# A change to a kernel

A Trainium2 kernel in raw Bass. Each change is traced through the code before it is run; then its result is given, and at the end why.

## The inputs

From the reference program:

~~~python
D_MODEL = 1024
BATCH = 1
SEQ = 1024
DEPTH = 1
GRID_W = 64
CTX_LEN = 256
CHUNK = 64
EPS = 1e-6
NEG_BIG = -1e30
ML_HEADS = 4
ML_QK = D_MODEL // 8
ML_V = D_MODEL // 4
GLA_HEADS = 4
GLA_QK = D_MODEL // 8
GLA_V = D_MODEL // 4
GLA_RANK = 16
GLA_TAU = 16.0
CONV_K = 3
N_GROUPS = 4
EXPERTS_PER_GROUP = 4
N_EXPERTS = N_GROUPS * EXPERTS_PER_GROUP
TOP_K = 2
D_EXPERT = D_MODEL // 2
MOE_BLOCK = 128
ML_QK_W = ML_HEADS * ML_QK
ML_V_W = ML_HEADS * ML_V
GLA_QK_W = GLA_HEADS * GLA_QK
GLA_V_W = GLA_HEADS * GLA_V
IN_SIZES = (ML_QK_W, ML_QK_W, ML_V_W, ML_V_W, 4 * ML_HEADS,
            GLA_QK_W, GLA_QK_W, GLA_V_W, GLA_V_W, 2 * GLA_RANK,
            D_MODEL, D_MODEL)
IN_WIDTH = sum(IN_SIZES)
kernel_name = 'hybrid_mlstm_gla_hmoe_dit'
_drawn_inputs = setup_inputs
def setup_inputs(seed: int = 0) -> dict:
    key = jax.random.key(seed)
    ks = jax.random.split(key, 26)
    def nrm(k, shape, scale):
        return jax.random.normal(k, shape, jnp.float32) * scale
    L = DEPTH
    d = D_MODEL
    inv = d ** -0.5
    gate_offset = jnp.array([0.0, 3.0], jnp.float32)[None, None, :, None]
    return {
        'x': nrm(ks[0], (BATCH, SEQ, d), 1.0),
        'c': nrm(ks[1], (BATCH, d), 1.0),
        'ctx': nrm(ks[2], (BATCH, CTX_LEN, d), 1.0),
        'c_ctx': nrm(ks[3], (d,), 1.0),
        'w_mod': nrm(ks[4], (L, d, 6 * d), 0.5 * inv),
        'b_mod': nrm(ks[5], (L, 6 * d), 0.01),
        'g_norm1': 1.0 + nrm(ks[6], (L, d), 0.1),
        'w_in': nrm(ks[7], (L, d, IN_WIDTH), inv),
        'ml_conv': nrm(ks[8], (L, CONV_K, CONV_K, 2 * ML_QK_W), 1.0 / CONV_K),
        'ml_conv_b': nrm(ks[9], (L, 2 * ML_QK_W), 0.01),
        'b_mgate': (nrm(ks[10], (L, 2, 2, ML_HEADS), 0.1) + gate_offset).reshape(L, 4 * ML_HEADS),
        'ml_norm': 1.0 + nrm(ks[11], (L, ML_V_W), 0.1),
        'gla_w2': nrm(ks[12], (L, 2, GLA_RANK, GLA_QK_W), GLA_RANK ** -0.5),
        'gla_b2': nrm(ks[13], (L, 2, GLA_QK_W), 0.01),
        'gla_norm': 1.0 + nrm(ks[14], (L, GLA_V_W), 0.1),
        'w_proj_m': nrm(ks[15], (L, ML_V_W, d), ML_V_W ** -0.5),
        'w_proj_g': nrm(ks[16], (L, GLA_V_W, d), GLA_V_W ** -0.5),
        'w_out': nrm(ks[17], (L, d, d), inv),
        'g_norm2': 1.0 + nrm(ks[18], (L, d), 0.1),
        'w_grp': nrm(ks[19], (L, d, N_GROUPS), inv),
        'b_grp': nrm(ks[20], (L, N_GROUPS), 0.01),
        'w_rexp': nrm(ks[21], (L, d, N_EXPERTS), inv),
        'b_rexp': nrm(ks[22], (L, N_EXPERTS), 0.01),
        'w_up': nrm(ks[23], (L, N_EXPERTS, d, 2 * D_EXPERT), inv),
        'w_down': nrm(ks[24], (L, N_EXPERTS, D_EXPERT, d), D_EXPERT ** -0.5),
        'g_final': 1.0 + nrm(ks[25], (d,), 0.1),
    }
def setup_inputs(seed=0):
    import zlib
    import numpy as np
    out = dict(_drawn_inputs(seed))
    spreads = {}
    factors = {'ctx': 4.483,
     'c_ctx': 6.714,
     'b_mod': 4.567,
     'ml_conv_b': 23.532,
     'ml_norm': 4.913,
     'gla_w2': 2.827,
     'gla_b2': 27.295,
     'gla_norm': 4.153,
     'b_grp': 36.402,
     'b_rexp': 33.886}
    for name, (base, spread) in spreads.items():
        noise = np.random.default_rng([zlib.crc32(name.encode()), seed]).standard_normal(out[name].shape)
        drawn = base * np.exp(spread * noise) if base else spread * noise
        out[name] = __import__('jax').numpy.asarray(drawn.astype(out[name].dtype))
    for name, factor in factors.items():
        out[name] = (out[name] * factor).astype(out[name].dtype)
    return out
~~~

## The kernel

This version passes the check below. Parts that the changes do not touch are left out, as marked.

~~~python
from contextlib import ExitStack
import concourse.bass as bass
from concourse import mybir
F32 = mybir.dt.float32
F32R = mybir.dt.float32r
I32 = mybir.dt.int32
ALU = mybir.AluOpType
ACT = mybir.ActivationFunctionType
AX = mybir.AxisListType
P = 128
D = 1024
KD = D // P
SEQ = 1024
CTX = 256
T = CTX + SEQ
NT = T // P
NC = CTX // P
# ... lines 18 to 21 left out
DK = 128
DV = 256
RANK = 16
TAU = 16.0
EPS = 1e-6
NEG_BIG = -1e30
LEVELS = 7
# ... lines 29 to 45 left out
def constants(nc, m, sem, w):
    with ExitStack() as ctx:
# ... lines 48 to 52 left out
        turned = sem("vec_turned")
# ... lines 54 to 100 left out
        def _(pe):
# ... lines 102 to 106 left out
            last.then_inc(turned, 1)
        @block.vector
        def _(dve):
            dve.wait_ge(turned, 1)
            dve.tensor_copy(m.vec[:, :, :], ps[:, :].rearrange("p (k n) -> p k n", k=KD)).then_inc(moved, 1)
            dve.wait_ge(moved, 1)
def modulation(nc, m, sem, w):
    GM = 6 * D // COLS
    with ExitStack() as ctx:
# ... lines 116 to 121 left out
        first = sb("mod_first", [2, P])
# ... lines 123 to 201 left out
        def _(dve):
            dve.wait_ge(bias_loaded, 32)
            with dve.Fori(0, GM // 2) as i:
                for j in range(2):
                    dve.wait_ge(rows_done, 2 * i + j + 1)
                    dve.tensor_tensor(row[:, j, :], rows_ps[j][:, :],
                                      bias[:, bass.ds((2 * i + j) * COLS, COLS)], ALU.add).then_inc(row_ready, 1)
# ... lines 209 to 213 left out
def norm_in(nc, m, sem, w):
    with ExitStack() as ctx:
# ... lines 216 to 222 left out
        stat, xn_ready, turned, moved = (sem(f"nin_{n}") for n in
# ... lines 224 to 226 left out
        def _(sp):
            def load(src, pair, tile):
                for j in range(2):
                    if not isinstance(pair, int):
                        sp.wait_ge(xn_ready, 2 * pair + j - 1)
                    sp.dma_start(xt[:, j, :], src[bass.ds((tile + j) * P, P), :]).then_inc(x_loaded[j], 16)
# ... lines 233 to 236 left out
        def _(act):
            def normalise(i):
                for j in range(2):
# ... lines 240 to 243 left out
                    act.activation(st[:, j, 1:2], st[:, j, 0:1], ACT.Ln, bias=m.eps[:, 0:1], scale=1.0 / D).then_inc(stat, 1)
                    act.wait_ge(stat, 3 * n + 2)
                    act.activation(st[:, j, 2:3], st[:, j, 1:2], ACT.Exp, scale=-0.5).then_inc(stat, 1)
                    act.wait_ge(stat, 3 * n + 3)
                    if not isinstance(i, int):
                        act.wait_ge(turned, n - 1)
                    act.activation(xn[:, j, :], xt[:, j, :], ACT.Copy, scale=st[:, j, 2:3]).then_inc(xn_ready, 1)
# ... lines 251 to 254 left out
        def _(pe):
            def turn(i):
                for j in range(2):
# ... lines 258 to 262 left out
                    last.then_inc(turned, 1)
# ... lines 264 to 267 left out
        def _(dve):
            def leave(i, stream):
                for j in range(2):
                    dve.wait_ge(turned, 2 * i + j + 1)
# ... lines 272 to 279 left out
            dve.wait_ge(moved, NT)
def project_qk(nc, m, sem, w):
    LAT, C0 = SEQ, SEQ
    IW = GRID_W + 2
    with ExitStack() as ctx:
# ... lines 285 to 305 left out
        def _(sp):
            def load(i, mixer, is_k, first):
                for j in range(2):
                    if first > 0:
                        sp.wait_ge(made, 2 * i + j - 1)
                    col = (2 * i + j) * P + (QG - 2 * COLS if mixer else QM)
                    sp.dma_start(wt[:, j, :, :], wsrc[:, :, bass.ds(col, P)]).then_inc(w_loaded[j], 16)
# ... lines 313 to 336 left out
        def _(dve):
            dve.wait_ge(cleared, 2)
            def convolve(i, mixer, is_k, first):
                if mixer:
                    return
                for j in range(2):
# ... lines 343 to 360 left out
                    for o, src, tp, start in taps:
                        wcol = m.vec[:, bass.ds(n, 1), tp:tp + 1].rearrange("p a b -> p (a b)")
# ... lines 363 to 374 left out
        def _(act):
            def finish(i, mixer, is_k, first):
                for j in range(2):
# ... lines 378 to 380 left out
                    if not mixer:
                        act.wait_ge(conv, n + 1)
                        t0, t1 = (0, T) if is_k else (CTX, T)
                        act.activation(dst[:, bass.ds(ch, 1), :].rearrange("p a t -> p (a t)"), acc[:, j, t0:t1],
                                       ACT.Silu, bias=m.vec[:, bass.ds(n, 1), CONV_B:CONV_B + 1]
                                       .rearrange("p a b -> p (a b)")).then_inc(done, 1)
                    else:
                        act.wait_ge(made, n + 1)
                        scale = 1.0 if is_k else float(DK) ** -0.5
                        off = CTX if is_k else 0
                        ins = act.activation(dst[:, bass.ds(ch, 1), off:off + SEQ].rearrange("p a t -> p (a t)"),
                                             ps[j][:, 0:LAT], ACT.Copy, scale=scale)
                        if is_k:
                            ins = act.activation(dst[:, bass.ds(ch, 1), 0:CTX].rearrange("p a t -> p (a t)"),
# ... lines 395 to 399 left out
def project_small(nc, m, sem, w):
    with ExitStack() as ctx:
# ... lines 402 to 410 left out
        def _(pool):
            pool.memset(wt[:, :, :], 0.0).then_inc(cleared, 1)
            pool.memset(bias[:, :], 0.0).then_inc(cleared, 1)
            pool.memset(m.w2[:, :, :], 0.0).then_inc(cleared, 1)
        @block.sync
        def _(sp):
# ... lines 417 to 423 left out
            for d in range(2):
                sp.dma_start(m.w2[16:32, d, :], w["gla_w2"][0, d]).then_inc(bias_loaded, 16)
# ... lines 426 to 441 left out
        def _(dve):
            dve.wait_ge(done, 2)
            for d in range(2):
                dve.tensor_copy(m.lr[:, d, :], ps[32 * d:32 * d + 32, 0:T]).then_inc(done, 1)
def split_h(nc, m, sem, w):
    with ExitStack() as ctx:
        split_hi, split_lo, stored = (sem(f"sh_{n}") for n in ("hi", "lo", "stored"))
# ... lines 449 to 458 left out
        def _(dve):
            for k in range(KD):
                dve.wait_ge(split_hi, k + 1)
                dve.tensor_tensor(m.h_lo[:, k, :], m.h_t[:, k, :], m.h_hi[:, k, :].bitcast(F32), ALU.subtract)\
# ... lines 463 to 472 left out
def project_rows(nc, m, sem, w, name, tiles, plan):
    PS = 4
    with ExitStack() as ctx:
# ... lines 476 to 490 left out
        def each(eng, body):
            at = 0
            for col, step, n, func, dst in plan:
                if n == 1:
                    body(at, 0, col, step, func, dst)
                else:
                    with eng.Fori(0, n) as i:
                        body(at + i, i, col, step, func, dst)
                at += n
        @block.sync
        def _(sp):
            def load(r, i, col, step, func, dst):
                for j in range(2):
                    if j or not (isinstance(r, int) and r == 0):
                        sp.wait_ge(lo_done, 2 * r + j)
                    sp.dma_start(raw[:, :, :], wsrc[:, :, bass.ds(col + step * i + COLS * j, COLS)])\
                        .then_inc(w_loaded, 16)
            each(sp, load)
        @block.tensor
        def _(pe):
            def multiply(r, i, col, step, func, dst):
                for j in range(2):
                    pe.wait_ge(lo_done, 2 * r + j + 1)
                    for q, t in enumerate(tiles):
                        n = per * r + nt * j + q
                        s = (nt * j + q) % PS
                        if not (isinstance(n, int) and n < PS):
# ... lines 518 to 526 left out
        def _(dve):
            def split(r, i, col, step, func, dst):
                for j in range(2):
                    dve.wait_ge(w_loaded, 32 * r + 16 * j + 16)
                    if not (isinstance(r, int) and r == 0):
# ... lines 532 to 534 left out
                    dve.tensor_tensor(w_lo[:, j, :, :], raw[:, :, :], w_hi[:, j, :, :].bitcast(F32), ALU.subtract)\
# ... lines 536 to 538 left out
        def _(act):
            def move(r, i, col, step, func, dst):
                for j in range(2):
                    for q in range(nt):
# ... lines 543 to 545 left out
                        if not (isinstance(n, int) and n < PS):
# ... lines 547 to 550 left out
        def _(pool):
            def store(r, i, col, step, func, dst):
                for j in range(2):
                    for q in range(nt):
# ... lines 555 to 557 left out
                        rows = dst[bass.ds(i, 1), q * P:(q + 1) * P, j * COLS:(j + 1) * COLS]
# ... lines 559 to 562 left out
def project_values(nc, m, sem, w):
    project_rows(nc, m, sem, w, "val", list(range(NT)), [(VM, 0, 1, ACT.Copy, m.vals[0:1]), (VG, 0, 1, ACT.Copy, m.vals[1:2])])
def project_gates(nc, m, sem, w):
    project_rows(nc, m, sem, w, "og", list(range(NC, NT)),
                 [(OM, 0, 1, ACT.Sigmoid, m.gates[0:1]), (RG, 0, 1, ACT.Silu, m.gates[1:2]),
                  (MGM, MGG - MGM, 2, ACT.Sigmoid, m.gates[2:4])])
def gate_rows(nc, m, sem, w):
    R = GATE_ROWS
    with ExitStack() as ctx:
# ... lines 572 to 578 left out
        prev = sb("gr_prev", [R, NT])
        end = sb("gr_end", [R, NT])
        dec = sb("gr_dec", [R, NT])
        cols = [ctx.enter_context(nc.psum_tensor(f"gr_cols{q}", [P, NT, GATE_ROWS], F32)) for q in range(3)]
        decps = ctx.enter_context(nc.psum_tensor("gr_decps", [P, 2 * HEADS, NT], F32))
        step, actd, turned, moved = (sem(f"gr_{n}") for n in ("step", "act_step", "turned", "moved"))
# ... lines 585 to 587 left out
        across = lambda a: a[:, :].rearrange("p (c a) -> p c a", a=1).to_broadcast([R, NT, P])
        @block.scalar
        def _(act):
# ... lines 591 to 596 left out
            then(act.activation(tmp[:, :], tmp[:, :], ACT.Exp, scale=-1.0))
            then(act.activation(tmp[:, :], tmp[:, :], ACT.Ln, bias=1.0))
            act.wait_ge(step, 13)
            then(act.activation(emt[:, :], mx[:, :], ACT.Exp, scale=-1.0))
            act.wait_ge(step, 18)
            then(act.activation(m.w_inter[:, :], m.w_inter[:, :], ACT.Exp))
            then(act.activation(wsrc[:, :], wsrc[:, :], ACT.Exp))
            then(act.activation(dec[:, :], dec[:, :], ACT.Exp))
        @block.vector
        def _(dve):
# ... lines 607 to 614 left out
            then(dve.scalar_tensor_tensor(out=lf[:, :], in0=m.gate_f[:, :], scalar=0.0, in1=tmp[:, :],
                                          op0=ALU.min, op1=ALU.subtract))
# ... lines 617 to 630 left out
            then(dve.tensor_copy(prev[FW, 1:NT], mv[FW, 0:NT - 1, P - 1]))
            then(dve.tensor_copy(prev[BW, 0:NC - 1], mv[BW, 1:NC, 0]))
            then(dve.tensor_copy(prev[BW, NT - 1:NT], mv[BW, 0:1, 0]))
            then(dve.tensor_copy(prev[BW, NC:NT - 1], mv[BW, NC + 1:NT, 0]))
            then(dve.tensor_tensor(m.gate_g[:, :], m.gate_i[:, :], b[:, :], ALU.subtract))
            then(dve.tensor_tensor(m.neg_m[:, :], b[:, :], mx[:, :], ALU.subtract))
            then(dve.tensor_tensor(chunks(m.w_inter), chunks(m.neg_m), across(prev), ALU.add))
            then(dve.memset(end[:, :], 0.0))
            nv = chunks(m.neg_m)
            then(dve.tensor_copy(end[FW, :], nv[FW, :, P - 1]))
            dve.tensor_copy(end[BW, :], nv[BW, :, 0]).then_inc(moved, 1)
            dve.wait_ge(moved, 5)
            dve.tensor_tensor(chunks(wsrc), chunks(m.gate_g), across(end), ALU.add).then_inc(step, 1)
            dve.tensor_tensor(dec[:, :], end[:, :], prev[:, :], ALU.add).then_inc(step, 1)
            dve.wait_ge(turned, 1)
# ... lines 646 to 651 left out
        def _(pe):
            pe.wait_ge(actd, 7)
            pe.wait_ge(step, 18)
            for q, src in enumerate((m.gate_g, wsrc, emt)):
                for c in range(NT):
                    pe.transpose(cols[q][:, c, :], src[:, c * P:(c + 1) * P], m.ident[0:R, 0:R])
            for r in range(2 * HEADS):
                last = pe.matmul(decps[:, r, :], m.row_of[:, r, :], dec[:, :], start=True, stop=True)
            last.then_inc(turned, 1)
def mlstm_scan(nc, m, sem, w):
    SC = float(DK) ** -0.5
    with ExitStack() as ctx:
        sb = lambda n, s: ctx.enter_context(nc.sbuf_tensor(n, s, F32))
        bank = lambda n, k=1: ctx.enter_context(nc.psum_tensor(n, [P, k * 512], F32))
# ... lines 666 to 687 left out
        def steps(eng, body):
            for d in range(2):
                body(d, 0, (0, NC - 1)[d], d, False)
            for d in range(2):
                body(2 + d, 1, (1, NC - 2)[d], d, False)
            with eng.Fori(NC, NT) as i:
                back = i * -1 + (NT - 1 + NC)
                for d in range(2):
                    body(2 * i + d, i, back if d else i, d, True)
        assert NC == 2
        @block.sync
        def _(sp):
            def load(u, i, c, d, out):
                if not (isinstance(i, int) and i == 0):
                    sp.wait_ge(state_made, u - 1)
                sp.dma_start(v[:, d, :], m.vals[0, bass.ds(c * P, P), :]).then_inc(v_loaded[d], 16)
            steps(sp, load)
# ... lines 705 to 708 left out
        def _(pool):
# ... lines 710 to 712 left out
            def mask(u, i, c, d, out):
                if out:
                    n = u - 2 * NC
# ... lines 716 to 723 left out
        def _(act):
            def stage(u, i, c, d, out):
                if not (isinstance(i, int) and i == 0):
                    act.wait_ge(keys_t, u - 1)
                act.activation(ks[:, d, :, :], m.km[:, :, bass.ds(c * P, P)], ACT.Copy, scale=SC).then_inc(k_ready, 1)
                if out:
                    n = u - 2 * NC
                    act.wait_ge(masked, n + 1)
                    act.activation(expo[:, d, :, :], expo[:, d, :, :], ACT.Exp).then_inc(exp_ready, 1)
            steps(act, stage)
        @block.tensor
        def _(pe):
            def chunk(u, i, c, d, out):
                n = u - 2 * NC
                after_first = not (isinstance(u, int) and u == 0)
                tok = bass.ds(c * P, P)
                if out:
# ... lines 741 to 745 left out
                    for h in range(HEADS):
                        last = pe.matmul(s_ps[:, h * P:(h + 1) * P], ks[:, d, h, :],
                                         m.qm[:, h, bass.ds(c * P - CTX, P)], start=True, stop=True)
# ... lines 749 to 751 left out
                    for h in range(HEADS):
                        last = pe.matmul(m_ps[:, h * P:(h + 1) * P], m.row_of[:, HEADS * d + h, :],
                                         m.neg_m[:, tok], start=True, stop=True)
# ... lines 755 to 758 left out
                    for h in range(HEADS):
                        last = pe.matmul(t_ps[:, h * P:(h + 1) * P], m.row_of[:, HEADS * d + h, :],
                                         m.w_inter[:, tok], start=True, stop=True)
# ... lines 762 to 767 left out
                for h in range(HEADS):
                    last = pe.transpose(t_ps[:, h * P:(h + 1) * P], ks[:, d, h, :], m.ident[:, :])
# ... lines 770 to 794 left out
            steps(pe, chunk)
        @block.vector
        def _(dve):
            dve.wait_ge(cleared, 3)
            def chunk(u, i, c, d, out):
                n = u - 2 * NC
                gcol = slice(32 * d, 32 * d + HEADS)
                ci = bass.ds(c, 1)
                per_key = lambda a, width: a[:, ci, gcol].rearrange("p a (h n) -> p (a h) n", n=1)\
                    .to_broadcast([P, HEADS, width])
                if out:
                    dve.wait_ge(maxes, n + 1)
                    dve.tensor_tensor(expo[:, d, :, :], heads(m_ps[:, :]), per_key(m.g_col, P), ALU.add)\
                        .then_inc(expo_ready, 1)
                    dve.wait_ge(inters, n + 1)
                    dve.tensor_tensor(qi[:, d, :, :], m.qm[:, :, bass.ds(c * P - CTX, P)], heads(t_ps[:, :]),
                                      ALU.mult).then_inc(qi_ready, 1)
                dve.wait_ge(keys_t, u + 1)
                dve.tensor_tensor(kw[:, d, :, :], heads(t_ps[:, :]), per_key(m.ws_col, P), ALU.mult)\
                    .then_inc(kw_ready, 1)
                if out:
                    dve.wait_ge(exp_ready, n + 1)
                    dve.wait_ge(scores, n + 1)
                    dve.tensor_tensor(wt[:, d, :, :], heads(s_ps[:, :]), expo[:, d, :, :], ALU.mult)\
                        .then_inc(w_ready, 1)
                    dve.wait_ge(out_made, n + 1)
                    dn = den[:, d, :]
                    dve.scalar_tensor_tensor(out=dn, in0=t_ps[:, 0:HEADS], scalar=-1.0,
                                             in1=m.emt_col[:, ci, gcol].rearrange("p a h -> p (a h)"),
                                             op0=ALU.mult, op1=ALU.max).then_inc(den_step, 1)
                    dve.wait_ge(den_step, 3 * n + 1)
                    dve.tensor_tensor(dn, t_ps[:, 0:HEADS], dn, ALU.max).then_inc(den_step, 1)
                    dve.wait_ge(den_step, 3 * n + 2)
                    dve.reciprocal(dn, dn).then_inc(den_step, 1)
                    dve.wait_ge(den_step, 3 * n + 3)
                    tile = bass.ds(c - NC, 1)
                    for h in range(HEADS):
                        o = hm[:, tile, h * DV:(h + 1) * DV].rearrange("p a n -> p (a n)")
                        last = dve.scalar_tensor_tensor(out=o, in0=num_ps[:, h * DV:(h + 1) * DV],
                                                        scalar=dn[:, h:h + 1], in1=o, op0=ALU.mult, op1=ALU.add)
                    last.then_inc(h_added, 1)
                dve.wait_ge(state_made, u + 1)
                dec = lambda h0, h1: m.dec_all[:, HEADS * d + h0:HEADS * d + h1, ci].rearrange("p h a -> p (h a)")
                dve.tensor_tensor(nvec[:, d, :], nvec[:, d, :], dec(0, HEADS), ALU.mult).then_inc(n_step, 1)
                for h in range(HEADS):
                    o = cmat[:, d, h * DV:(h + 1) * DV]
                    last = dve.scalar_tensor_tensor(out=o, in0=o, scalar=dec(h, h + 1),
                                                    in1=st_ps[:, h * DV:(h + 1) * DV], op0=ALU.mult, op1=ALU.add)
                dve.wait_ge(n_step, u + 1)
                dve.tensor_tensor(nvec[:, d, :], nvec[:, d, :], small_ps[:, 8:8 + HEADS], ALU.add).then_inc(c_ready, 1)
            steps(dve, chunk)
# ... lines 846 to 851 stand in the diff
        v = sb("gl_v", [P, 2, D])
        z = sb("gl_z", [P, 2, H * P])
        l1p = sb("gl_log1p", [P, 2, H * P])
        b = sb("gl_b", [P, 2, H * P])
        ex = sb("gl_exp", [P, LEVELS + 2, H * P])
        ks = sb("gl_k", [P, 2, H, P])
        kl = sb("gl_k_level", [P, 2, LEVELS, H * P])
        ql = sb("gl_q_level", [P, LEVELS, H * P // 2])
        qe = sb("gl_q_in", [P, H, P])
        ke = sb("gl_k_out", [P, H, P])
        ket = sb("gl_k_out_t", [P, H, P])
        at = sb("gl_scores", [P, H * P])
        smat = sb("gl_s", [P, 2, D])
        og = sb("gl_o", [P, NL, D])
        z_ps, dg_ps = bank("gl_z_ps"), bank("gl_dg_ps")
        lv_ps = [bank(f"gl_lv_ps{q}") for q in range(2)]
        o_ps, st_ps = bank("gl_o_ps", 2), bank("gl_st_ps", 2)
        v_loaded = [sem(f"gl_v_loaded{d}") for d in range(2)]
        (cleared, k_ready, z_made, z_ready, z_abs, log_ready, la_ready, b_ready, ex_in, ex_ready, qk_ready,
         qe_ready, ke_ready, dg_made, dg_left, lv_made, lv_left, turned, ket_ready, o_made, o_added, state_made,
         s_ready, stored) = (
            sem(f"gl_{n}") for n in (
# ... lines 874 to 894 stand in the diff
            steps(sp, load)
            sp.wait_ge(o_added, 2 * NL)
            sp.dma_start(m.og.rearrange("(c p) n -> p c n", p=P), og[:, :, :]).then_inc(stored, 16)
            sp.wait_ge(stored, 16)
        @block.gpsimd
        def _(pool):
            pool.memset(smat[:, :, :], 0.0).then_inc(cleared, 1)
            pool.memset(og[:, :, :], 0.0).then_inc(cleared, 1)
            pool.memset(kl[:, :, :, :], 0.0).then_inc(cleared, 1)
        def halves(ap, l):
            v4 = ap.rearrange("p (j two i) -> p two j i", two=2, i=1 << l)
# ... lines 906 to 944 stand in the diff
                        pe.wait_ge(dg_left, n)
                    else:
                        pe.wait_ge(s_ready, u)
                    for h in range(H):
# ... lines 949 to 970 stand in the diff
                    pe.wait_ge(lv_left, LEVELS * n + LEVELS)
                    pe.wait_ge(s_ready, u)
                    for h in range(H):
                        o = o_ps[:, h * DV:(h + 1) * DV]
                        pe.matmul(o, at[:, h * P:(h + 1) * P], v[:, d, h * DV:(h + 1) * DV], start=True, stop=False)
                        last = pe.matmul(o, qe[:, h, :], smat[:, d, h * DV:(h + 1) * DV], start=False, stop=True)
                    last.then_inc(o_made, 1)
                elif not first:
                    pe.wait_ge(s_ready, u)
                pe.wait_ge(ket_ready, u + 1)
                for h in range(H):
# ... lines 982 to 999 stand in the diff
                dve.wait_ge(la_ready, u + 1)
# ... lines 1001 to 1025 stand in the diff
                    dve.wait_ge(turned, u)
# ... lines 1027 to 1033 stand in the diff
                        e = parts(heads(ex[:, l, :]))
                        dve.tensor_tensor(ql[:, l, :].rearrange("p (h j i) -> p h j i", h=H, i=hl),
                                          parts(qc)[:, q_half], e[:, q_half], ALU.mult)
# ... lines 1037 to 1057 stand in the diff
                dve.wait_ge(state_made, u + 1)
                for h in range(H):
                    o = smat[:, d, h * DV:(h + 1) * DV]
# ... lines 1061 to 1066 stand in the diff
        sb = lambda n, s: ctx.enter_context(nc.sbuf_tensor(n, s, F32))
        bank = lambda n, k=1: ctx.enter_context(nc.psum_tensor(n, [P, k * 512], F32))
        wp = sb("mo_w_proj", [P, 2, KD, D])
        wo = sb("mo_w_out", [P, KD, D])
        wr = sb("mo_w_router", [P, KD, GROUPS + EXPERTS])
        hin = sb("mo_in", [P, 2, 4, D])
        mg = sb("mo_merge", [P, 2, D])
        xt = sb("mo_x", [P, D])
        yt = sb("mo_y_t", [P, 2, KD, P])
        y = sb("mo_y", [P, 2, D])
# ... lines 1077 to 1092 left out
        def pipeline(eng, *stages):
# ... lines 1094 to 1100 left out
            with eng.Fori(2, NL // 2 - 1) as i:
# ... lines 1102 to 1106 left out
        def rows(ap, n):
            return ap[bass.ds(n * P, P), :]
        @block.sync
        def _(sp):
            def load_in(n, j):
                sp.dma_start(hin[:, j, 0, :], rows(m.hm, n)).then_inc(in_loaded[j], 16)
                sp.dma_start(hin[:, j, 1, :], rows(m.og, n)).then_inc(in_loaded[j], 16)
                sp.dma_start(hin[:, j, 2:4, :], m.gates[0:2, bass.ds(n * P, P), :].rearrange("g p n -> p g n"))\
                    .then_inc(in_loaded[j], 16)
            load_in(0, 0)
            for q, name in enumerate(("w_proj_m", "w_proj_g")):
# ... lines 1118 to 1126 left out
            def a(n, j, half, first, final):
                if not first:
                    sp.wait_ge(s["yg_part"], n)
                sp.dma_start(mg[:, :, :], m.gates[2:4, bass.ds(n * P, P), :].rearrange("g p n -> p g n"))\
# ... lines 1131 to 1151 left out
        def _(act):
            def norms(n, j, half):
# ... lines 1154 to 1160 left out
                act.activation(st[:, j, 1, :], st[:, j, 0, :], ACT.Ln, bias=m.eps[:, 0:1], scale=1.0 / DV)\
                    .then_inc(s["stat"], 1)
                act.wait_ge(s["stat"], 2 * n + 2)
                act.activation(st[:, j, 2, :], st[:, j, 1, :], ACT.Exp, scale=-0.5).then_inc(s["rstd"], 1)
# ... lines 1165 to 1167 left out
            def c(n, j, half, first, final):
# ... lines 1169 to 1171 left out
                act.activation(st2[:, 1:2], st2[:, 0:1], ACT.Ln, bias=m.eps[:, 0:1], scale=1.0 / D)\
                    .then_inc(s["stat2"], 1)
                act.wait_ge(s["stat2"], 3 * n + 2)
                act.activation(st2[:, 2:3], st2[:, 1:2], ACT.Exp, scale=-0.5).then_inc(s["stat2"], 1)
# ... lines 1176 to 1179 left out
                act.activation(h2[:, :], x1[:, j, :], ACT.Copy, scale=st2[:, 2:3]).then_inc(s["xn"], 1)
# ... lines 1181 to 1200 left out
        def _(dve):
# ... lines 1202 to 1213 left out
            def norm_col(row):
                return m.vec[:, :, row:row + 1].to_broadcast([P, KD, P])
            def turned(n, j, half, first, final):
# ... lines 1217 to 1234 left out
            def mixed(n, j, half, first, final):
                dve.wait_ge(s["made_out"], n + 1)
                if not isinstance(n, int) or n >= 2:
                    dve.wait_ge(s["h2_free"], n)
                dve.tensor_tensor(x1[:, j, :], p_m[:, :], spread[:, 0, :], ALU.mult).then_inc(s["x1_part"], 1)
            def router(n, j, half, first, final):
# ... lines 1241 to 1243 left out
                dve.tensor_copy(m.logits[:, bass.ds(n, 1), :], tp_g[:, 0:GROUPS + EXPERTS]
                                .rearrange("p (a n) -> p a n", a=1)).then_inc(s["logits"], 1)
            gated(0, 0)
            pipeline(dve, (turned, 0), (part_m, 0), (y_turned, 1), (part_g, 0), (mixed, 1), (router, 2))
            dve.wait_ge(s["logits"], NL)
        @block.tensor
        def _(pe):
            pe.wait_ge(s["w_loaded"], 16 * 5)
            def turn(dst, src):
                for k in range(KD):
                    last = pe.transpose(dst[:, k * P:(k + 1) * P], src[:, k * P:(k + 1) * P], m.ident[:, :])
# ... lines 1255 to 1261 left out
            def branch_m(n, j, half, first, final):
                pe.wait_ge(s["y_ready"], n + 1)
                turn(tp_m, hin[:, j, 0, :]).then_inc(s["t_m"], 1)
                if not isinstance(n, int) or n >= 3:
# ... lines 1266 to 1268 left out
                if not isinstance(n, int) or n >= 2:
# ... lines 1270 to 1295 left out
def route(nc, m, sem, w):
    G, E, N = PER_GROUP, EXPERTS, NL
    BIG = 1e30
    with ExitStack() as ctx:
# ... lines 1300 to 1327 left out
        which = sb("rt_which", [P, BLOCKS])
# ... lines 1329 to 1336 left out
        over = lambda ap, shape: ap.to_broadcast(shape)
# ... lines 1338 to 1344 left out
        def _(pool):
# ... lines 1346 to 1355 left out
            for k in range(TOP_K):
                for n in range(N):
                    pool.indirect_dma_start(
                        out=m.row_tok, out_offset=bass.IndirectOffsetOnAxis(ap=place[:, k, n:n + 1], axis=0),
# ... lines 1360 to 1362 left out
        def _(act):
            act.wait_ge(step, 3)
            act.activation(eg[:, :, :], eg[:, :, :], ACT.Exp).then_inc(exps, 1)
            act.wait_ge(exps, 1)
            act.wait_ge(built, 6)
            act.activation(x[:, :], x[:, :], ACT.Exp).then_inc(exps, 1)
# ... lines 1369 to 1374 left out
        def _(dve):
# ... lines 1376 to 1382 left out
            then(tt(lg[:, :, :], m.logits[:, :, :],
                    bias[:, :].rearrange("p (a n) -> p a n", a=1).to_broadcast([P, N, GROUPS + E]), ALU.add))
            grp = lg[:, :, 0:GROUPS]
            wide = lambda ap: ap.rearrange("p (n a) -> p n a", a=1).to_broadcast([P, N, 4])
            then(dve.tensor_reduce(mx[:, :], grp, AX.X, ALU.max))
            then(tt(eg[:, :, :], grp, wide(mx[:, :]), ALU.subtract))
# ... lines 1389 to 1391 left out
            prefer = rank4[:, :].rearrange("p (a n) -> p a n", a=1).to_broadcast([P, N, 4])
# ... lines 1393 to 1398 left out
            then(tt(sel[:, :, :, :], lg[:, :, GROUPS:].rearrange("p n (g e) -> p n g e", g=GROUPS),
                    hot[:, 0].rearrange("p n (g a) -> p n g a", a=1).to_broadcast([P, N, GROUPS, 4]), ALU.mult))
# ... lines 1401 to 1407 left out
            then(tt(x[:, :], e12[:, 1, :], e12[:, 0, :], ALU.subtract))
            dve.sem_inc(built, 1)
            for k in range(TOP_K):
                for g in range(GROUPS):
                    then(tt(hots[:, k, :, g, :], hot[:, 1 + k], hot[:, 0, :, g:g + 1].to_broadcast([P, N, 4]),
# ... lines 1413 to 1430 left out
            then(tt(le[:, :, :], ends[:, :].rearrange("p (a e) -> p a e", a=1).to_broadcast([P, BLOCKS, E]),
                    which[:, :].rearrange("p (b a) -> p b a", a=1).to_broadcast([P, BLOCKS, E]), ALU.is_le))
            then(dve.tensor_reduce(blk[:, :], le[:, :, :], AX.X, ALU.add))
            then(ts(m.block_e[:, 0:BLOCKS], blk[:, :], float(E - 1), None, ALU.min))
            then(tt(ends[:, :], ends[:, :], blocks[:, :], ALU.subtract))
            then(tt(base[:, :, :], cum_ps[:, :].rearrange("p (n e) -> p n e", e=E), pre[:, 0:N, :], ALU.add))
            then(dve.scalar_tensor_tensor(out=base[:, :, :],
                                          in0=ends[:, :].rearrange("p (a e) -> p a e", a=1).to_broadcast([P, N, E]),
# ... lines 1439 to 1448 left out
def experts(nc, m, sem, w):
    with ExitStack() as ctx:
        sb = lambda n, s, dt=F32: ctx.enter_context(nc.sbuf_tensor(n, s, dt))
        bank = lambda n, k=1: ctx.enter_context(nc.psum_tensor(n, [P, k * 512], F32))
        HK = FF // P
        PIECE = KD * FF
# ... lines 1455 to 1458 left out
        lo = sb("ex_w_lo", [P, 3, PIECE], F32R)
# ... lines 1460 to 1477 left out
        def each(eng, body):
            for b in range(2):
                body(b, b, 0)
            with eng.Fori(1, BLOCKS // 2) as i:
                for j in range(2):
                    body(2 * i + j, j, i)
            if BLOCKS % 2:
                body(BLOCKS - 1, (BLOCKS - 1) % 2, BLOCKS // 2)
        late = lambda b, n: not isinstance(b, int) or b >= n
        more = lambda b: not isinstance(b, int) or b < BLOCKS - 1
        @block.sync
        def _(sp):
            def load(b, q):
                e = sp.value_load(m.block_e[0:1, bass.ds(b, 1)], min_val=0, max_val=EXPERTS - 1)
                if late(b, 1):
                    sp.wait_ge(lo_done[q], 2 * b)
                if q < 2:
                    src = w["w_up"][0][bass.ds(e, 1)].rearrange("a (k p) n -> p (a k) n", p=P)
                    src = src[:, :, q * FF:(q + 1) * FF]
                else:
                    src = w["w_down"][0][bass.ds(e, 1)].rearrange("a (k p) n -> p (a k) n", p=P)
                sp.dma_start(raw[:, q, :].rearrange("p (k n) -> p k n", n=FF if q < 2 else D), src)\
                    .then_inc(loaded[q], 16)
            def step(b, j, half):
                if more(b):
                    load(b + 1, 0)
                    load(b + 1, 1)
                load(b, 2)
            load(0, 0)
            load(0, 1)
            each(sp, step)
        @block.gpsimd
        def _(pool):
            pool.dma_start(table[:, :], m.row_tok.rearrange("(p b) a -> p (b a)", p=P)).then_inc(s["table"], 16)
            pool.wait_ge(s["table"], 16)
            def gather(b, j, half):
                if late(b, 2):
                    pool.wait_ge(s["t_x"], b - 1)
                pool.tensor_copy(idx[:, j:j + 1], table[:, bass.ds(b, 1)]).then_inc(s["idx"], 1)
                pool.wait_ge(s["idx"], b + 1)
                pool.sem_inc(s["gather_begun"], 1)
                pool.indirect_dma_start(out=xg[:, j, :], out_offset=None, in_=m.h2,
                                        in_offset=bass.IndirectOffsetOnAxis(ap=idx[:, j:j + 1], axis=0))\
# ... lines 1521 to 1523 left out
        def _(pe):
            def product(dst, a_hi, a_lo, q, at, k, first, last):
                ka = slice(k * P, (k + 1) * P)
                pe.matmul(dst, a_hi[:, ka], hi[:, q, at:at + 512], start=first, stop=False)
                pe.matmul(dst, a_hi[:, ka], lo[:, q, at:at + 512], start=False, stop=False)
                return pe.matmul(dst, a_lo[:, ka], hi[:, q, at:at + 512], start=False, stop=last)
            def turn_x(b, j, half):
                pe.wait_ge(gathered[j], 16 * half + 16)
                if late(b, 1):
                    pe.wait_ge(s["x_lo"], b)
                for k in range(KD):
                    last = pe.transpose(x_ps[:, k * P:(k + 1) * P], xg[:, j, k * P:(k + 1) * P], m.ident[:, :])
                last.then_inc(s["t_x"], 1)
            def down(b, j, half):
                pe.wait_ge(lo_done[2], 2 * b + 2)
                pe.wait_ge(s["h_lo"], b + 1)
                if late(b, 1):
# ... lines 1541 to 1546 left out
            def step(b, j, half):
                pe.wait_ge(s["x_lo"], b + 1)
                if late(b, 1):
# ... lines 1550 to 1569 left out
        def _(act):
# ... lines 1571 to 1579 left out
            def out(b, j, half):
# ... lines 1581 to 1585 left out
                act.dma_start(m.y_rows[bass.ds(b * P, P), :], yo[:, j, :]).then_inc(stored[j], 16)
# ... lines 1587 to 1640 left out
def combine(nc, m, sem, w):
    with ExitStack() as ctx:
# ... lines 1643 to 1672 left out
        def _(act):
            for n in range(NL):
# ... lines 1675 to 1680 left out
                act.activation(st[:, n, 2:3], st[:, n, 1:2], ACT.Exp, scale=-0.5).then_inc(stat, 1)
# ... lines 1682 to 1708 left out
        def sem(name):
            used.append(nc.alloc_semaphore(name))
            return used[-1]
# ... lines 1712 to 1716 left out
        def place(stack, name, shape, dt=F32):
            return stack.enter_context(nc.sbuf_tensor(name, shape, dt))
        def dram(name, shape, dt=F32):
# ... lines 1720 to 1734 left out
        m.ident = place(top, "ident", [P, P])
        m.ones = place(top, "ones", [P, P])
        m.before = place(top, "before", [P, P])
# ... lines 1738 to 1806 left out
~~~

## The check

Each version is built for the chip and then run in the instruction-level simulator with its race detector on. The run must end, and the outputs must be finite and agree with the reference within bounds. A version can fail by a data race, a semaphore race, a deadlock, NaN or inf, wrong values, a read of memory that it has not written, or a refusal by the build. The simulator fills memory that was never written with NaN and refuses most reads of bytes that still belong to an earlier tile. The race detector takes semaphore waits and drains, with what follows from them, as order. Queue order serves between TensorE's matmuls and transposes, except in the row-tile case below; on another engine it does not order a compute instruction's write after an earlier compute instruction's read, whatever the distance. It also counts as data races, when nothing orders them, two engines on one PSUM bank and 32-partition quadrant, reads included; two matmuls from different row tiles of one tiling mode into one bank and quadrant; and two Pool instructions in which different Q7 cores both read or both write the same 16 partitions, the cores being counted from each operand's start partition. A wait on an engine's compute instruction covers its earlier compute instructions. Most reads of SBUF or PSUM bytes last written under another tensor's name are refused, padding included.

## Change 1, to the kernel above

~~~diff
--- before.py
+++ after.py
@@ -846,6 +846,8 @@
 def gla_scan(nc, m, sem, w):
     H = HEADS
     Q_IN, K_OUT = LEVELS, LEVELS + 1
+    FIRST = 4
+    ORDER = list(range(FIRST, LEVELS)) + list(range(FIRST))
     with ExitStack() as ctx:
         sb = lambda n, s: ctx.enter_context(nc.sbuf_tensor(n, s, F32))
         bank = lambda n, k=1: ctx.enter_context(nc.psum_tensor(n, [P, k * 512], F32))
@@ -874,21 +876,24 @@
                 "cleared", "k_ready", "z_made", "z_ready", "z_abs", "log_ready", "la_ready", "b_ready", "ex_in",
                 "ex_ready", "qk_ready", "qe_ready", "ke_ready", "dg_made", "dg_left", "lv_made", "lv_left",
                 "turned", "ket_ready", "o_made", "o_added", "state_made", "s_ready", "stored"))
+        lv_in, lv_exp = sem("gl_lv_in"), sem("gl_lv_exp")
         lv_seen = sem("gl_lv_seen")
         block = ctx.enter_context(nc.Block())
         heads = lambda ap: ap.rearrange("p (h n) -> p h n", h=H)
         def steps(eng, body):
-            for d in range(2):
-                body(d, 0, (0, NC - 1)[d], d, False)
-            for d in range(2):
-                body(2 + d, 1, (1, NC - 2)[d], d, False)
-            with eng.Fori(NC, NT) as i:
+            body(0, 0, 0, 0, False, NC - 1)
+            body(1, 0, NC - 1, 1, False, 1)
+            body(2, 1, 1, 0, False, NC - 2)
+            body(3, 1, NC - 2, 1, False, NC)
+            with eng.Fori(NC, NT - 1) as i:
                 back = i * -1 + (NT - 1 + NC)
-                for d in range(2):
-                    body(2 * i + d, i, back if d else i, d, True)
+                body(2 * i, i, i, 0, True, back)
+                body(2 * i + 1, i, back, 1, True, i + 1)
+            body(2 * NT - 2, NT - 1, NT - 1, 0, True, NC)
+            body(2 * NT - 1, NT - 1, NC, 1, True, None)
         @block.sync
         def _(sp):
-            def load(u, i, c, d, out):
+            def load(u, i, c, d, out, following):
                 if not (isinstance(i, int) and i == 0):
                     sp.wait_ge(state_made, u - 1)
                 sp.dma_start(v[:, d, :], m.vals[1, bass.ds(c * P, P), :]).then_inc(v_loaded[d], 16)
@@ -906,39 +911,57 @@
             return v4[:, 0], v4[:, 1]
         @block.scalar
         def _(act):
-            def chunk(u, i, c, d, out):
-                first = isinstance(u, int) and u == 0
+            def logs(u, d):
                 act.wait_ge(z_ready, u + 1)
                 act.activation(l1p[:, d, :], z[:, d, :], ACT.Abs).then_inc(z_abs, 1)
                 act.wait_ge(z_abs, 2 * u + 1)
                 act.activation(l1p[:, d, :], l1p[:, d, :], ACT.Exp, scale=-1.0).then_inc(z_abs, 1)
                 act.wait_ge(z_abs, 2 * u + 2)
                 act.activation(l1p[:, d, :], l1p[:, d, :], ACT.Ln, bias=1.0).then_inc(log_ready, 1)
+            def chunk(u, i, c, d, out, following):
+                first = isinstance(u, int) and u == 0
+                n = u - 2 * NC
                 if out:
                     if d == 1:
-                        act.wait_ge(dg_made, u - 2 * NC)
+                        act.wait_ge(dg_made, n)
                     act.activation(ks[:, d, :, :], m.kg[:, :, bass.ds(c * P, P)], ACT.Copy).then_inc(k_ready, 1)
                 act.wait_ge(ex_in, u + 1)
-                lo = 0 if out else Q_IN
+                lo = FIRST if out else Q_IN
                 act.activation(ex[:, lo:, :], ex[:, lo:, :], ACT.Exp, scale=1.0 / TAU).then_inc(ex_ready, 1)
+                if out:
+                    act.wait_ge(lv_in, n + 1)
+                    act.activation(ex[:, 0:FIRST, :], ex[:, 0:FIRST, :], ACT.Exp, scale=1.0 / TAU)\
+                        .then_inc(lv_exp, 1)
                 act.wait_ge(turned, u + 1)
                 if not first:
                     act.wait_ge(state_made, u)
                 act.activation(ket[:, :, :], heads(z_ps[:, :]), ACT.Copy).then_inc(ket_ready, 1)
+                if following is not None:
+                    logs(u + 1, 1 - d)
+            logs(0, 0)
             steps(act, chunk)
         @block.tensor
         def _(pe):
             pe.wait_ge(cleared, 3)
-            def chunk(u, i, c, d, out):
+            def decays(c, d):
+                for h in range(H):
+                    last = pe.matmul(z_ps[:, h * P:(h + 1) * P], m.w2[:, d, h * DK:(h + 1) * DK],
+                                     m.lr[:, d, bass.ds(c * P, P)], start=True, stop=True)
+                last.then_inc(z_made, 1)
+            def chunk(u, i, c, d, out, following):
                 n = u - 2 * NC
                 first = isinstance(u, int) and u == 0
-                tok = bass.ds(c * P, P)
-                if not first:
-                    pe.wait_ge(ket_ready, u)
+                def next_decays():
+                    if following is not None:
+                        pe.wait_ge(ket_ready, u + 1)
+                        decays(following, 1 - d)
+                pe.wait_ge(ke_ready, u + 1)
+                pe.wait_ge(z_ready, u + 1)
                 for h in range(H):
-                    last = pe.matmul(z_ps[:, h * P:(h + 1) * P], m.w2[:, d, h * DK:(h + 1) * DK],
-                                     m.lr[:, d, tok], start=True, stop=True)
-                last.then_inc(z_made, 1)
+                    last = pe.transpose(z_ps[:, h * P:(h + 1) * P], ke[:, h, :], m.ident[:, :])
+                last.then_inc(turned, 1)
+                if not out:
+                    next_decays()
                 if out:
                     pe.wait_ge(k_ready, n + 1)
                     if d == 1:
@@ -949,22 +972,19 @@
                         last = pe.matmul(dg_ps[:, h * P:(h + 1) * P], ks[:, d, h, :],
                                          m.qg[:, h, bass.ds(c * P - CTX, P)], start=True, stop=True)
                     last.then_inc(dg_made, 1)
-                    for l in range(LEVELS):
-                        pe.wait_ge(qk_ready, LEVELS * n + l + 1)
-                        if l >= 2:
-                            pe.wait_ge(lv_left, LEVELS * n + l - 1)
+                    for at_l, l in enumerate(ORDER):
+                        if at_l == 2:
+                            next_decays()
+                        pe.wait_ge(qk_ready, LEVELS * n + at_l + 1)
+                        if at_l >= 2:
+                            pe.wait_ge(lv_left, LEVELS * n + at_l - 1)
                         elif d == 1:
                             pe.wait_ge(lv_left, LEVELS * n)
                         for h in range(H):
-                            last = pe.matmul(lv_ps[l % 2][:, h * P // 2:(h + 1) * P // 2],
+                            last = pe.matmul(lv_ps[at_l % 2][:, h * P // 2:(h + 1) * P // 2],
                                              kl[:, d, l, h * P:(h + 1) * P],
                                              ql[:, l, h * P // 2:(h + 1) * P // 2], start=True, stop=True)
                         last.then_inc(lv_made, 1)
-                pe.wait_ge(ke_ready, u + 1)
-                pe.wait_ge(z_ready, u + 1)
-                for h in range(H):
-                    last = pe.transpose(z_ps[:, h * P:(h + 1) * P], ke[:, h, :], m.ident[:, :])
-                last.then_inc(turned, 1)
                 pe.wait_ge(v_loaded[d], 16 * i + 16)
                 if out:
                     pe.wait_ge(qe_ready, n + 1)
@@ -982,18 +1002,17 @@
                     last = pe.matmul(st_ps[:, h * DV:(h + 1) * DV], ket[:, h, :], v[:, d, h * DV:(h + 1) * DV],
                                      start=True, stop=True)
                 last.then_inc(state_made, 1)
+            decays(0, 0)
             steps(pe, chunk)
         @block.vector
         def _(dve):
             dve.wait_ge(cleared, 3)
-            def chunk(u, i, c, d, out):
-                n = u - 2 * NC
-                first = isinstance(u, int) and u == 0
-                end = P - 1 if d == 0 else 0
+            def take_z(u, d):
                 dve.wait_ge(z_made, u + 1)
                 dve.tensor_tensor(heads(z[:, d, :]), heads(z_ps[:, :]),
                                   m.vec[:, HEADS * d:HEADS * d + HEADS, B2:B2 + 1].to_broadcast([P, H, P]), ALU.add)\
                     .then_inc(z_ready, 1)
+            def sums(u, d):
                 dve.wait_ge(log_ready, u + 1)
                 dve.scalar_tensor_tensor(out=z[:, d, :], in0=z[:, d, :], scalar=0.0, in1=l1p[:, d, :],
                                          op0=ALU.min, op1=ALU.subtract).then_inc(la_ready, 1)
@@ -1001,25 +1020,36 @@
                 back = slice(None, None, -1) if d else slice(None)
                 dve.tensor_tensor_scan(b[:, d, back], m.restart[:, d, 0:H * P][:, back], z[:, d, back], 0.0,
                                        ALU.mult, ALU.add).then_inc(b_ready, 1)
+            def level_exponents(l, d):
+                hl = 1 << l
+                early, late = halves(b[:, d, :], l)
+                e_early, e_late = halves(ex[:, l, :], l)
+                shape = [P, H * P // 2 // hl, hl]
+                if d == 0:
+                    mid = early[:, :, hl - 1:hl].to_broadcast(shape)
+                    dve.tensor_tensor(e_late, late, mid, ALU.subtract)
+                    return dve.tensor_tensor(e_early, mid, early, ALU.subtract)
+                mid = late[:, :, 0:1].to_broadcast(shape)
+                dve.tensor_tensor(e_early, early, mid, ALU.subtract)
+                return dve.tensor_tensor(e_late, mid, late, ALU.subtract)
+            def chunk(u, i, c, d, out, following):
+                n = u - 2 * NC
+                first = isinstance(u, int) and u == 0
+                end = P - 1 if d == 0 else 0
                 dve.wait_ge(b_ready, u + 1)
                 bd = b[:, d, :]
+                if not first:
+                    dve.wait_ge(s_ready, u)
                 if out:
-                    for l in range(LEVELS):
-                        hl = 1 << l
-                        early, late = halves(bd, l)
-                        e_early, e_late = halves(ex[:, l, :], l)
-                        shape = [P, H * P // 2 // hl, hl]
-                        if d == 0:
-                            mid = early[:, :, hl - 1:hl].to_broadcast(shape)
-                            dve.tensor_tensor(e_late, late, mid, ALU.subtract)
-                            dve.tensor_tensor(e_early, mid, early, ALU.subtract)
-                        else:
-                            mid = late[:, :, 0:1].to_broadcast(shape)
-                            dve.tensor_tensor(e_early, early, mid, ALU.subtract)
-                            dve.tensor_tensor(e_late, mid, late, ALU.subtract)
+                    for l in ORDER[:LEVELS - FIRST]:
+                        level_exponents(l, d)
                 dve.tensor_copy(ex[:, Q_IN, :], bd)
                 dve.tensor_tensor(heads(ex[:, K_OUT, :]), heads(bd)[:, :, end:end + 1].to_broadcast([P, H, P]),
                                   heads(bd), ALU.subtract).then_inc(ex_in, 1)
+                if out:
+                    for l in ORDER[LEVELS - FIRST:]:
+                        last = level_exponents(l, d)
+                    last.then_inc(lv_in, 1)
                 dve.wait_ge(ex_ready, u + 1)
                 kc = m.kg[:, :, bass.ds(c * P, P)]
                 if not first:
@@ -1027,7 +1057,9 @@
                 dve.tensor_tensor(ke[:, :, :], kc, heads(ex[:, K_OUT, :]), ALU.mult).then_inc(ke_ready, 1)
                 if out:
                     qc = m.qg[:, :, bass.ds(c * P - CTX, P)]
-                    for l in range(LEVELS):
+                    for at_l, l in enumerate(ORDER):
+                        if at_l == LEVELS - FIRST:
+                            dve.wait_ge(lv_exp, n + 1)
                         hl = 1 << l
                         q_half, k_half = (1, 0) if d == 0 else (0, 1)
                         parts = lambda ap: ap.rearrange("p h (j two i) -> p two h j i", two=2, i=hl)
@@ -1037,21 +1069,27 @@
                         dve.tensor_tensor(parts(heads(kl[:, d, l, :]))[:, k_half], parts(kc)[:, k_half],
                                           e[:, k_half], ALU.mult).then_inc(qk_ready, 1)
                     dve.tensor_tensor(qe[:, :, :], qc, heads(ex[:, Q_IN, :]), ALU.mult).then_inc(qe_ready, 1)
+                if following is not None:
+                    take_z(u + 1, 1 - d)
+                if out:
                     dve.wait_ge(dg_made, n + 1)
                     dve.tensor_tensor(heads(at[:, :]), heads(dg_ps[:, :]),
                                       m.ident[:, :].rearrange("p (a n) -> p a n", a=1).to_broadcast([P, H, P]),
                                       ALU.mult).then_inc(dg_left, 1)
                     dve.wait_ge(dg_left, n + 1)
-                    for l in range(LEVELS):
+                    for at_l, l in enumerate(ORDER):
                         hl = 1 << l
-                        dve.wait_ge(lv_made, LEVELS * n + l + 1)
-                        if l:
-                            dve.wait_ge(lv_left, LEVELS * n + l)
+                        dve.wait_ge(lv_made, LEVELS * n + at_l + 1)
+                        if at_l:
+                            dve.wait_ge(lv_left, LEVELS * n + at_l)
                         dve.sem_inc(lv_seen, 1)
                         sel = halves(at[:, :], l)[1 - d]
                         mask = m.level_mask[:, d, l, :].rearrange("p (j i) -> p j i", i=hl)
-                        data = lv_ps[l % 2][:, 0:H * P // 2].rearrange("p (j i) -> p j i", i=hl)
+                        data = lv_ps[at_l % 2][:, 0:H * P // 2].rearrange("p (j i) -> p j i", i=hl)
                         dve.copy_predicated(sel, mask, data).then_inc(lv_left, 1)
+                if following is not None:
+                    sums(u + 1, 1 - d)
+                if out:
                     dve.wait_ge(o_made, n + 1)
                     o = og[:, bass.ds(c - NC, 1), :].rearrange("p a n -> p (a n)")
                     dve.tensor_tensor(o, o_ps[:, :], o, ALU.add).then_inc(o_added, 1)
@@ -1061,6 +1099,8 @@
                     last = dve.scalar_tensor_tensor(out=o, in0=o, scalar=ex[:, Q_IN, h * P + end:h * P + end + 1],
                                                     in1=st_ps[:, h * DV:(h + 1) * DV], op0=ALU.mult, op1=ALU.add)
                 last.then_inc(s_ready, 1)
+            take_z(0, 0)
+            sums(0, 0)
             steps(dve, chunk)
 def mix_out(nc, m, sem, w):
     with ExitStack() as ctx:
~~~

### Trace

1. Hunks, in order.
 - FIRST = 4, ORDER = [4, 5, 6, 0, 1, 2, 3].
 - New semaphores `lv_in` and `lv_exp`; `steps` gains `following` and peels its last trip; `load` takes the extra argument.
 - ScalarE: `logs` split off and run one chunk ahead; the exponential is split into `ex[:, 4:]` and `ex[:, 0:4]`.
 - TensorE: `decays` (z_ps) one chunk ahead, key transposes (z_ps) moved to the front, levels in ORDER with bank `lv_ps[at_l % 2]`.
 - VectorE: `take_z`, `sums` and `level_exponents` split off; new wait on `s_ready`; products and `copy_predicated` in ORDER; prologue calls `take_z(0, 0)` and `sums(0, 0)`.

2. Does `following` name the next chunk's c? NC = 2, NT = 10. Peeled c values are 0, 1, 1, 0 for u = 0..3. The `following` arguments are 1, 1, 0, 2, and u = 4 is i = 2, c = 2. In the loop i = 2..8, u = 2i passes `back` = 11 - i, which is c of u + 1. u = 2i + 1 passes i + 1, which is c of the next forward chunk; at i = 8 that is 9, c of peeled u = 18. u = 18 passes 2, the c of u = 19, which passes None. Directions alternate, so `1 - d` is right. The last loop `back` was 2 at i = 9 and the peeled value is NC = 2. All 20 chunks are kept.

3. z_ps, first trips. TensorE `decays(0, 0)` gives z_made 1; VectorE reads it (z_ready 1); ScalarE `logs(0, 0)` gives log_ready 1; `sums` gives b_ready 1. Chunk 0: ex_in 1, ex_ready 1, ke_ready 1. TensorE waits `ke_ready, u + 1` and `z_ready, u + 1`, then transposes into z_ps (turned 1). ScalarE copies to ket (ket_ready 1). `next_decays` waits ket_ready 1 and rewrites z_ps (z_made 2); `take_z(1, 1)` waits for 2 and gives z_ready 2. In chunk 1 the transposes wait for z_ready 2.
 Each hand-over of the bank passes a semaphore, so TensorE, ScalarE and VectorE never meet there. The decay matmuls have K = 32 and the transposes K = 128; ket_ready and z_ready separate both directions anyway.

4. Can the early `decays` deadlock in an output chunk? Take u = 4, n = 0. TensorE transposes, then waits k_ready 1, which ScalarE gives at chunk start, and s_ready 4. Positions 0 and 1 need qk_ready 1 and 2, levels 4 and 5, available after ex_ready. At position 2 it waits ket_ready 5. ScalarE reaches that after `lv_in` 1, turned 5 and state_made 4. VectorE issues `lv_in` before it waits for ex_ready, and turned 5 was issued before dg, so ScalarE proceeds. VectorE does all seven products with only `lv_exp` as an outside wait, then `take_z(5, 1)` waits z_made 6, which follows ket_ready 5. It has not yet been needed for lv_left: positions 0 and 1 do not wait for this chunk's values. Position 2 then waits lv_left 1, which VectorE gives after `take_z`. No cycle.
 `sums(5, 1)` waits log_ready 6; ScalarE gets there after ket and z_ready 6, both already given.

5. For d = 1, u = 5, n = 1: ScalarE waits `dg_made, n` = 1, made in chunk 4. TensorE waits dg_left 1 for dg_ps and lv_left 7 for both lv banks. VectorE gave both in chunk 4. Positions 2..6 wait 7n + at_l - 1, the release of position at_l - 2, which used the same bank. For d = 0, s_ready u stands in for TensorE's waits on dg_left and, at positions 0 and 1, on lv_left, since it follows the preceding chunk's last `copy_predicated`. Position 6 uses bank 0, as does the next position 0, and both waits cover it.

6. `ex` is single. Could chunk u + 1 overwrite ex while a VectorE read of chunk u is in flight? Queue order would not suffice. The reads are the products, ke, qe, and the `ex[:, Q_IN, ...]` scalar in the smat update. The new `dve.wait_ge(s_ready, u)` waits for the smat update itself, which is the last VectorE instruction of the preceding chunk; earlier ones are covered. Non-output chunks have the same wait except u = 0, which has no predecessor.

7. The ex split. ex_in follows writes to rows 4, 5, 6, 7, 8; ScalarE exponentiates `ex[:, 4:]`. Meanwhile VectorE writes rows 0..3: disjoint bytes. `lv_in` sits on the second subtraction of level 3, and covers the earlier ones; early and late halves fill each row. ScalarE waits `lv_in, n + 1`, then gives lv_exp. VectorE waits for it at `at_l == LEVELS - FIRST`, position 3, level 0. Positions 0..2 read rows 4..6 under ex_ready. qe and ke read rows 7 and 8, also in that part. For a non-output chunk lo = 7, so no unwritten row is read.

8. Run-ahead buffers, `z`, `l1p`, `b`, two slots by d. During chunk u, `take_z(u + 1)` rewrites `z[:, 1 - d]`, last read by the scan of `sums(u - 1)`; the wait on b_ready for that chunk closes it, and log_ready covers ScalarE's Abs read. ScalarE's Abs rewrites `l1p[:, 1 - d]` after z_ready u + 2, whose VectorE increment follows the earlier subtraction that read l1p. The scan rewrites `b[:, 1 - d]`, last read in chunk u - 1 by the exponents; `s_ready, u` covers those. Inside `sums`, `la_ready` separates the subtraction from the scan, and log_ready follows z_ready. z_abs gains two per u, agreeing with 2u + 1 and 2u + 2.

9. ke, ket, ks, ql, kl, qe. ke is rewritten after `turned, u`. ket is rewritten after `state_made, u`, which follows its reading matmuls. ks slot 0 at n has the wait dg_made n - 1 of the preceding d = 1 chunk, which covers chunk n - 2; slot 1 waits dg_made n. ql and kl are rewritten after the previous chunk's lv_made 7n wait; qe and at after its o_made n wait. st_ps and smat keep `s_ready, u` and `state_made, u + 1`. kl's other half stays at the memset zero, since the half depends only on d and level.

10. Does the changed level order alter values? `at` starts as diagonal times identity, and each level copies through its own mask in `level_mask[:, d, l]`. The construction of the mask is left out. Splitting by halves of size 2^l makes a key-query pair belong to one level, the bit where they first differ, so the copies land on disjoint elements and order does not matter. `kl`, `ql` and the masks are indexed by l, and the bank and counters by at_l on both engines, consistently. Repeated copies to `at` wait `lv_left, 7n + at_l`.

11. Leftovers. `tok` was used only in the moved matmul. `last` is rebound before each `then_inc`. `v_loaded[d], 16 * i + 16` with i = 9 gives 160, ten loads per slot, correct. No buffer grows; two semaphores are added. The decays of expression `(i + 1) * P` and `back * P` are of a form used already. The operands are the same tensors on the same engines, with ScalarE's slice `ex[:, 0:4, :]` in SBUF, legal.

12. Forecast: no fault is found. The riskiest new access is the early `decays` write of z_ps among the level matmuls, closed by `pe.wait_ge(ket_ready, u + 1)` before it and `pe.wait_ge(z_ready, u + 1)` before the next transposes; next is the reuse of ex, closed by `dve.wait_ge(s_ready, u)`. What remains open is register use for added expressions. The version should pass.

Verdict before the run: it passes the check (chance of passing: 92 in 100).

### Result

The version passed the check.

## Why change 1 passed

A near version failed with a data race:

~~~text
RaceCondition: Single-core race (core 0)
WRITE(gl_exp) without proper synchronization with prior op READ(gl_exp) which is DVE instruction #561, but this WRITE is only synchronized with DVE instructions through #560.
Prior Instruction I-6346 : DVE TensorScalarPtr wait:S[gl_state_made]>=1 out=[dt.float32@gl_s_set:[[2048, 128], [1, 256]]] in=[dt.float32@gl_s_set:[[2048, 128], [1, 256]], dt.float32@gl_exp_set+3711:[[4608, 128], [1, 1]], dt.float32@gl_st_ps_set:[[1024, 128], [1, 256]]] op0=AluOpType.mult reverse0=False op1=AluOpType.add reverse1=False apply_transpose=False is_tensor_scalar_addr=False is_scalar_tensor_tensor=True is_tensor_tensor_scan=False negate_second_output=False 
[cut]
~~~

From that version to this one:

~~~diff
--- before.py
+++ after.py
@@ -974,4 +974,6 @@
                     last.then_inc(dg_made, 1)
                     for at_l, l in enumerate(ORDER):
+                        if at_l == 2:
+                            next_decays()
                         pe.wait_ge(qk_ready, LEVELS * n + at_l + 1)
                         if at_l >= 2:
@@ -979,6 +981,4 @@
                         elif d == 1:
                             pe.wait_ge(lv_left, LEVELS * n)
-                        if at_l == LEVELS - FIRST:
-                            next_decays()
                         for h in range(H):
                             last = pe.matmul(lv_ps[at_l % 2][:, h * P // 2:(h + 1) * P // 2],
@@ -1039,4 +1039,6 @@
                 dve.wait_ge(b_ready, u + 1)
                 bd = b[:, d, :]
+                if not first:
+                    dve.wait_ge(s_ready, u)
                 if out:
                     for l in ORDER[:LEVELS - FIRST]:
~~~

The change computes chunk u + 1's prefix sums during chunk u, so `dve.wait_ge(b_ready, u + 1)` at the top of a chunk no longer covers the tail of the chunk before it. `b_ready` now rises in `sums(u + 1, 1 - d)`, which is issued before the `smat` update that reads `ex[:, Q_IN, h * P + end:h * P + end + 1]`. `ex` has a single copy, and the next chunk begins by overwriting it on the same VectorE queue.

The line that keeps it right is `if not first: dve.wait_ge(s_ready, u)`. `last.then_inc(s_ready, 1)` sits on the final head's update, and the wait covers the earlier heads too.

The near version lacks that line. Its message names the prior read as a DVE instruction with `gl_exp_set+3711` as scalar operand: 3711 = 7·512 + 127, row Q_IN, column 127, so head 0 with `end` = 127. The unsynchronised WRITE of `gl_exp` is likely `dve.tensor_copy(ex[:, Q_IN, :], bd)`; the cut message does not print it. The check's rule decides: VectorE queue order does not order a write after an earlier read. The moved `next_decays()` also differs, but the message concerns neither `z_ps` nor TensorE.

On a chip. No chip run of this version is shown, and a pass in the simulator leaves that open.

The trace in hindsight. The forecast was right. Step 6 decided it: it named the single `ex`, the scalar read in the `smat` update and the new `s_ready` wait. Step 8 holds for `z[:, 1 - d]`, "last read by the scan of `sums(u - 1)`". `take_z(u + 1)` rewrites the slot used by chunk u - 1, whose last reads are the scan and, for ScalarE, `Abs`, and the waits that the step names cover both. The pass settles step 12's doubt about registers for the added expressions. Step 10 rested on the left-out mask construction, and the pass settles its values.

To carry over. When part of a chunk's work moves ahead into the preceding chunk, check whether a wait that used to follow the preceding chunk's last read of a single-copy buffer still does, since on VectorE queue order does not order the next write after that read in this check.
